# A change to a kernel

A Trainium2 kernel in raw Bass. Each change is traced through the code before it is run; then its result is given, and at the end why.

## The inputs

From the reference program:

~~~python
D_MODEL = 1024
BATCH = 1
SEQ = 256
DEPTH = 2
N_META = 16
LRU_WIDTH = D_MODEL
LRU_HEADS = 4
LRU_BLOCK = LRU_WIDTH // LRU_HEADS
LRU_C = 8.0
CONV_WIDTH = 4
GDN_HEADS = 8
GDN_HEAD_DIM = 128
GDN_WIDTH = GDN_HEADS * GDN_HEAD_DIM
GDN_CHUNK = 64
AB_SPLITS = (LRU_WIDTH, 2 * LRU_WIDTH, 2 * LRU_WIDTH + 3 * GDN_WIDTH,
             2 * LRU_WIDTH + 4 * GDN_WIDTH, 2 * LRU_WIDTH + 4 * GDN_WIDTH + GDN_HEADS)
AB_IN_COLS = 2 * LRU_WIDTH + 4 * GDN_WIDTH + 2 * GDN_HEADS
AB_MIX_WIDTH = LRU_WIDTH + GDN_WIDTH
S5_GROUP = 16
S5_STATE = 64
S5_GROUPS = D_MODEL // S5_GROUP
N_EXPERTS = 64
TOP_K = 8
N_GROUPS = 8
TOPK_GROUPS = 4
EXPERT_FF = 256
SHARED_FF = 256
ROUTED_SCALE = 2.5
ALPHA = (2.0 * DEPTH) ** 0.25
BETA = (8.0 * DEPTH) ** -0.25
N_EVEN = (DEPTH + 1) // 2
N_ODD = DEPTH // 2
LN_EPS = 1e-5
NORM_EPS = 1e-6
kernel_name = 'hybrid_rglru_gdn_s5_moe_deepnorm'
~~~

The reference program's inputs, by name, type and shape:

~~~text
x: float32 [1, 256, 1024]
meta_tokens: float32 [16, 1024]
ab_w_in: float32 [1, 1024, 6160]
ab_conv_w: float32 [1, 4, 1024]
ab_conv_b: float32 [1, 1024]
lru_w_r: float32 [1, 4, 256, 256]
lru_b_r: float32 [1, 1024]
lru_w_i: float32 [1, 4, 256, 256]
lru_b_i: float32 [1, 1024]
lru_lambda: float32 [1, 1024]
gdn_conv_w: float32 [1, 4, 3072]
gdn_a_log: float32 [1, 8]
gdn_dt_bias: float32 [1, 8]
gdn_norm_w: float32 [1, 128]
ab_w_out: float32 [1, 2048, 1024]
s5_lambda_re: float32 [1, 64, 64]
s5_lambda_im: float32 [1, 64, 64]
s5_log_dt: float32 [1, 64]
s5_b_re: float32 [1, 64, 64, 16]
s5_b_im: float32 [1, 64, 64, 16]
s5_c_re: float32 [1, 64, 16, 64]
s5_c_im: float32 [1, 64, 16, 64]
s5_d: float32 [1, 1024]
s5_w_out: float32 [1, 1024, 2048]
moe_w_router: float32 [2, 1024, 64]
moe_router_bias: float32 [2, 64]
moe_w_gate: float32 [2, 64, 1024, 256]
moe_w_up: float32 [2, 64, 1024, 256]
moe_w_down: float32 [2, 64, 256, 1024]
moe_shared_w_gate: float32 [2, 1024, 256]
moe_shared_w_up: float32 [2, 1024, 256]
moe_shared_w_down: float32 [2, 256, 1024]
ln_mix_g: float32 [2, 1024]
ln_mix_b: float32 [2, 1024]
ln_ffn_g: float32 [2, 1024]
ln_ffn_b: float32 [2, 1024]
~~~

## The kernel

This version passes the check below. Parts that the changes do not touch are left out, as marked.

~~~python
import math
from contextlib import ExitStack
import numpy as np
import concourse.bass as bass
from concourse import mybir
ALU = mybir.AluOpType
ACT = mybir.ActivationFunctionType
AX_X = mybir.AxisListType.X
F32 = mybir.dt.float32
I32 = mybir.dt.int32
U32 = mybir.dt.uint32
P = 128
D = 1024
META = 16
SEQ = 256
T = META + SEQ
DC = D // P
DEPTH = 2
ALPHA = (2.0 * DEPTH) ** 0.25
LN_EPS = 1e-5
# ... lines 21 to 32 left out
S5_TILES = 32
# ... lines 34 to 36 left out
E = 64
# ... lines 38 to 43 left out
GATE_UP = 2 * D * FF // P
# ... lines 45 to 69 left out
def view(t, at, *dims):
    flat, names = t[:, at:at + math.prod(dims)], "abcd"[:len(dims)]
    if len(dims) == 1:
        return flat
    return flat.rearrange(f"p ({' '.join(names)}) -> p {' '.join(names)}", **dict(zip(names, dims)))
# ... lines 75 to 83 left out
        self.eng, self.sem, self.n = eng, sem, 0
# ... lines 85 to 90 left out
        self.nc, self.prefix, self.held = nc, prefix, []
# ... lines 92 to 103 left out
    link(v.scalar_tensor_tensor(out=w, in0=w, scalar=2.0, in1=e, op0=ALU.mult, op1=ALU.mult))
# ... lines 105 to 110 left out
        link(v.scalar_tensor_tensor(out=out, in0=out, scalar=log1p_coef(k), in1=w2, op0=ALU.add, op1=ALU.mult))
def log1p_end(v, link, out, w):
    link(v.scalar_tensor_tensor(out=out, in0=out, scalar=1.0, in1=w, op0=ALU.add, op1=ALU.mult))
def in_projection(nc, k, ctx, mem):
# ... lines 115 to 120 left out
    hT, ring, ones = mem["hT"], mem["dense"], mem["ones"]
    with ExitStack() as inner:
        sem = inner.enter_context(Signals(nc))
        upper, low = mem["upper"], mem["route_consts"]
        cin = view(low, 2 * DC * STATES + STEP * 2 * S5_TILES, 4, T + CONV - 1)
        ps, sums = mem["bank"][0:4], mem["bank"][4:6]
        sq = inner.enter_context(nc.sbuf_tensor("qk_squares", [P, 2, T], F32))
        nrm = inner.enter_context(nc.sbuf_tensor("qk_norms", [P, 2, T], F32))
        small = inner.enter_context(nc.sbuf_tensor("decay_scratch", [BD_ROWS, 5, T], F32))
# ... lines 130 to 133 left out
        beta, G, c8, eps = mem["beta_G"][0:HEADS], mem["beta_G"][decay_rows], mem["c8"], mem["eps"]
        logit, keys, gb, kb_o, sel8 = bd[decay_rows], qkv[:, 0:DC, :], mem["gb"], mem["kb_o"], mem["sel8"]
        decayed, s_bc, s_gb, s_kb = sem("decays_done"), sem("bcast_ready"), sem("g_rows_done"), sem("kb_done")
        squared, summed, rooted, normed = sem("qk_squared"), sem("qk_summed"), sem("qk_rooted"), sem("qk_normed")
        decay_in, decay_exp, act_step = sem("decay_in"), sem("decay_exp"), sem("inproj_act_step")
        loaded, h_loaded = sem("inproj_loaded"), [sem(f"h_pair{i}_loaded") for i in range(4)]
# ... lines 140 to 146 left out
        powers, turned, moved = sem("s5_powers_done"), sem("s5_coefs_turned"), sem("s5_coefs_moved")
# ... lines 148 to 327 left out
            def _(pool):
                link = Chain(pool, prep_step).done
                link(pool.memset(smem["s5_out"][:], 0.0))
                pool.wait_ge(angles, 3)
                pool.wait_ge(sines, 4)
                pool.wait_ge(coefs, 1)
                s5_powers(pool, link, smem, powers)
                pool.wait_ge(raw_loaded, 48)
                s5_output_weights(pool, link, k, smem)
                s5_tables(pool, link, k, smem)
                pool.wait_ge(spread, 16 * 8)
                pool.wait_ge(kept, 16)
                s5_input_weights(pool, link, k, smem)
                pool.wait_ge(mem["cw_stored"], 16 * (STEP + 1))
                for p in range(2):
                    pool.wait_ge(mem["fed_stored"][p], 16 * (STEP // 2))
                pool.wait_ge(mem["turns_stored"], 16)
# ... lines 345 to 403 left out
def group_mixers(nc, k, ctx, mem):
    qkv, xa, y, ring = mem["qkv"], mem["xa"], mem["y"], mem["dense"]
    ident, ident2, offmask, causal = mem["ident"], mem["ident2"], mem["offmask"], mem["causal"]
# ... lines 407 to 410 left out
    with ExitStack() as inner:
        sem = inner.enter_context(Signals(nc))
        sb = lambda name, shape: inner.enter_context(nc.sbuf_tensor(name, shape, F32))
        bank = mem["bank"]
# ... lines 415 to 419 left out
        LT = view(mem["route_consts"], 0, 5, 4, P)
# ... lines 421 to 423 left out
        near, Yn = (sb(n, [P, 4, 4, HALF]) for n in ("L_near", "Y_near"))
# ... lines 425 to 433 left out
# ... lines 434 to 446 stand in the diff
# ... lines 447 to 471 left out
        with nc.Block(no_gpsimd_drain=True) as block:
            @block.sync
            def _(sp):
                sp.dma_start(ring[:, 1], w_out[0][:, :, BLOCK:]).then_inc(w_out_ready[1][0], 16)
                spread_s5_inputs(sp, k, mem)
                sp.wait_ge(s_lg, 16)
                sp.dma_start(ring[:, 0], w_out[0][:, :, 0:BLOCK]).then_inc(w_out_ready[0][0], 16)
                def second_half(half):
                    sp.wait_ge(half_used[half], 1)
                    sp.dma_start(ring[:, half], w_out[1][:, :, half * BLOCK:(half + 1) * BLOCK]).then_inc(
                        w_out_ready[half][1], 16)
                sp.wait_ge(s_o, 6)
                load_gate_up(sp, k, mem, 0, 0, 0)
                load_router(sp, k, mem, 0)
                for name in EXPERT_CONSTS:
                    sp.dma_start(mem[name][:], k[name]).then_inc(mem["expert_consts"], 16)
                second_half(0)
                load_gate_up(sp, k, mem, 0, 1, 1)
                load_gate_up(sp, k, mem, 0, 2, 2)
                second_half(1)
                load_gate_up(sp, k, mem, 0, 3, 3)
                for j in range(FIXED):
                    load_down(sp, k, mem, 0, j, j)
                sp.wait_ge(projected, DC + 4)
                load_shared_gate_up(sp, k, mem, 0)
            @block.tensor
            def _(pe):
# ... lines 499 to 703 left out
                    project(m, 0)
# ... lines 705 to 719 stand in the diff
                    act.wait_ge(s_lg, i + 1)
                    act.activation(gates[:, i, :], bank[2 + i % 2][:, 0:T], ACT.Sigmoid,
                                   bias=mem["lru_b"][:, i:i + 1]).then_inc(s_gate, 1)
# ... lines 723 to 732 left out
                for c in range(DC):
                    act.wait_ge(s_u, c + 1)
                    act.activation(lru_t[:, c, :], gates[:, c, :], ACT.Tanh, scale=c8[:, c:c + 1]).then_inc(s_th, 1)
# ... lines 736 to 748 left out
                def roots(i):
# ... lines 750 to 757 left out
                    act.activation(o_rt[0:n, cc, hs], o_sq[0:n, cc, hs], ACT.Sqrt, scale=1.0 / P,
                                   bias=mem["eps"][0:n, 0:1]).then_inc(s_rt, 1)
                for i, (lv, s) in enumerate(work):
# ... lines 761 to 769 left out
                    act.copy(T1[rows, i % 2, cols], bank[i % 2][rows, cols]).then_inc(s_t1c, 1)
                    if i % 3 == 0 and i < 3 * DC:
                        c = i // 3
                        act.activation(lru_sq[:, c, :], gates[:, c, :], ACT.Square).then_inc(s_sq, 1)
                    if i % 3 == 0 and 0 < i <= 3 * DC:
                        c = i // 3 - 1
                        act.wait_ge(s_m, c + 1)
                        act.activation(lru_t[:, c, :], lru_t[:, c, :], ACT.Sqrt, scale=-1.0).then_inc(s_sqrt, 1)
# ... lines 778 to 781 left out
                for i in range(2, 6, 2):
                    values_in(i)
# ... lines 784 to 789 stand in the diff
                pool.wait_ge(mem["consts_loaded"], 16 * 11)
                pool.wait_ge(s_gate, 16)
                for c in range(DC):
                    pool.tensor_tensor(gates[:, DC + c, :], gates[:, DC + c, :], xa[:, c, :], ALU.mult).then_inc(s_u, 1)
                for s, (cc, h0, nh) in enumerate(SETS):
                    n = CHUNKS[cc][1]
                    pool.wait_ge(s_dexp, s + 1)
                    d = LT[0:n, s].rearrange("p a b -> p (a b)")[:, 0:nh * n].rearrange("p (h t) -> p h t", h=nh)
                    pool.tensor_tensor(d, d, causal[0:n, 0:n].unsqueeze(1).broadcast_to([n, nh, n]),
                                       ALU.mult).then_inc(s_mask, 1)
                pool.wait_ge(s_lt, 10)
                for mi, (lv, s) in enumerate(masked):
                    nh, w = heads(s), width(s)
                    if mi >= AHEAD:
                        i = place[masked[mi - AHEAD]]
                        pool.wait_ge(s_t1, i + 1)
                        if masked[mi - AHEAD][0] == 0:
                            pool.wait_ge(s_x2, 2 * (i + 1))
                    rows = slice(0, P) if s < 4 else slice(0, META)
                    src = near[:, s] if s < 4 else LT[rows, 4].rearrange("p a b -> p (a b)")[:, 0:nh * w].rearrange(
                        "p (h t) -> p h t", h=nh)
                    o = LTo[rows, mi % AHEAD, 0:nh * w].rearrange("p (h t) -> p h t", h=nh)
                    pool.tensor_tensor(o, src, offmask[rows, lv, 0:w].unsqueeze(1).broadcast_to([rows.stop, nh, w]),
                                       ALU.mult).then_inc(s_lto, 1)
# ... lines 814 to 819 stand in the diff
# ... lines 820 to 823 left out
                for q, dst in enumerate((colg, colb)):
                    src = bank[q][:, 0:3 * HEADS].rearrange("p (c h) -> p c h", c=3)
                    link(dve.tensor_copy(dst[0:META, 0, :], src[0:META, 0, :]))
                    dve.tensor_copy(dst[:, 1:3, :], src[:, 1:3, :]).then_inc(s_colc, 1)
# ... lines 828 to 831 left out
                dve.tensor_tensor(kd[:], egl[:], colg[:], ALU.subtract).then_inc(s_kdx, 1)
                for s, (cc, h0, nh) in enumerate(SETS):
                    t0, n = CHUNKS[cc]
# ... lines 835 to 844 left out
                for i in range(12):
                    cc, q, half = i // 4, i // 2 % 2, i % 2
                    t0, n = CHUNKS[cc]
# ... lines 848 to 964 left out
                def residual(m, q):
                    n = q * DC + m
                    dve.wait_ge(projected, n + 1)
                    src = bank[(2, 3, 0, 1)[m % (4 if q else 2)]][:, 0:T]
# ... lines 969 to 995 left out
# ... lines 996 to 1001 stand in the diff
    if s < 4:
        return mem["experts"][:, s, 0:GATE_UP], mem["experts"][:, s, GATE_UP:]
    if s == 4:
        return dense[:, 0:GATE_UP], dense[:, GATE_UP:size]
    return mem["gate_up_5"][:], dense[:, size:size + FC * D]
# ... lines 1007 to 1015 left out
def load_router(sp, k, mem, layer):
    loaded = mem["router_loaded"]
# ... lines 1018 to 1022 left out
    w_gu, _ = shared_weights(mem)
# ... lines 1024 to 1027 left out
    _, w_dn = shared_weights(mem)
# ... lines 1029 to 1037 left out
def load_first_experts(sp, k, mem, layer, js=range(FIXED)):
# ... lines 1039 to 1042 left out
def layer_norm(mem, sem, sb):
    hN, acc, ones, ln, eps = mem["hT"], mem["acc"], mem["ones"], mem["ln_par"], mem["eps"]
    sums, sqs = mem["bank"][0:2]
    sq, mean, rstd = sb("ln_sq", [P, DC, T]), sb("ln_mean", [P, T]), sb("ln_rstd", [P, T])
    meaned, centred, squared, sq_summed, logged, rooted, scaled, out = (sem(f"ln_{n}") for n in (
        "meaned", "centred", "squared", "sq_summed", "logged", "rooted", "scaled", "out"))
# ... lines 1049 to 1053 left out
    def scalar(act):
# ... lines 1055 to 1061 left out
        for c in range(DC):
            gain, shift = (ln[:, (2 + i) * DC + c:(2 + i) * DC + c + 1] for i in range(2))
            act.wait_ge(scaled, c + 1)
            act.activation(hN[:, c, :], hN[:, c, :], ACT.Identity, scale=gain, bias=shift).then_inc(out, 1)
    def vector(dve):
        dve.tensor_scalar(mean[:], sums[:, 0:T], 1.0 / D, None, ALU.mult).then_inc(meaned, 1)
        dve.wait_ge(meaned, 1)
        for c in range(DC):
            dve.tensor_tensor(hN[:, c, :], acc[:, c, :], mean[:], ALU.subtract).then_inc(centred, 1)
        dve.wait_ge(rooted, 1)
        for c in range(DC):
            dve.tensor_tensor(hN[:, c, :], hN[:, c, :], rstd[:], ALU.mult).then_inc(scaled, 1)
# ... lines 1074 to 1076 left out
def expert_exchange(nc, mem, layer, held):
    W = T - first_token(layer)
    sem = held.enter_context(Signals(nc, f"x{layer}_"))
    sb = lambda name, shape, dt=F32: held.enter_context(nc.sbuf_tensor(f"x{layer}_{name}", shape, dt))
    ex = {"xg": sb("xg", [P, 2, D]), "selw": sb("selw", [P, AHEAD, P]), "gsb": sb("gsb", [P, 2, W]), "hit": sb("hit", [P, W]),
          "sg": sb("sg", [P, 4, W]), "idf": sb("idf", [P, 1]), "idx": sb("idx", [P, 4, 1], I32)}
    for name in ("xg_zero", "going", "unit_selected", "rows_broadcast", "gates_in", "scatter_ready", "index_summed",
                 "index_ready"):
# ... lines 1085 to 1092 stand in the diff
def shared_half(pe, mem, ex, hN, bank, j, cs=range(DC)):
    q, m = divmod(j, FC)
    W, w_gu = hN.shape[-1], shared_weights(mem)[0]
    for c in cs:
        mm = pe.matmul(bank[:, 0:W], w_gu[:, c, q * FF + m * P:q * FF + (m + 1) * P], hN[:, c, :],
# ... lines 1098 to 1103 left out
def shared_gate(dve, mem, ex, banks, m, W):
    dve.wait_ge(ex["sh_act"], m + 1)
    dve.wait_ge(ex["sh_gu"], FC + m + 1)
    held = mem["shared_act"][:, m, 0:W]
# ... lines 1108 to 1136 left out
def gather(pool, mem, ex, i):
    pool.wait_ge(ex["index_ready"], i + 1)
    pool.sem_inc(ex["going"], 1)
    pool.indirect_dma_start(
# ... lines 1141 to 1146 stand in the diff
    hN, ident, pg, ones, ln, eps = mem["hT"][:, :, first:], mem["ident"], mem["pg"], mem["ones"], mem["ln_par"], mem["eps"]
    with ExitStack() as inner:
# ... lines 1149 to 1167 stand in the diff
        m8 = sb("m8", [P, NT * GROUPS, 8])
        gs, rk, gm = (sb(n, [P, NT, GROUPS]) for n in ("gs", "rk", "gm"))
        cmp, eq = sb("cmp", [P, NT * GROUPS, GROUPS]), sb("eq", [P, NT * GROUPS, GROUPS])
        t8, ws = sb("t8", [P, NT, 8]), sb("ws", [P, NT])
# ... lines 1172 to 1176 left out
        key_off, number, ranks, twice, extras = (sort[:, a:b] for a, b in (
# ... lines 1178 to 1188 stand in the diff
            "keys_ready", "keys_spread", "ranks_ready", "sorted", "count_ready"))
        warmed, ordered = sem("table_held"), sem("order_ready")
        gain = lambda c: ln[:, 4 * layer * DC + c:4 * layer * DC + c + 1]
        shift = lambda c: ln[:, (4 * layer + 1) * DC + c:(4 * layer + 1) * DC + c + 1]
        with nc.Block(no_gpsimd_drain=True) as block:
            @block.sync
            def _(sp):
                if layer > 0:
                    load_shared_gate_up(sp, k, mem, layer)
                load_shared_down(sp, k, mem, layer)
                sp.wait_ge(ordered, 1)
                load_expert(sp, k, mem, layer, RING - 1)
# ... lines 1201 to 1209 stand in the diff
                pool.wait_ge(stored, 16 * sum(len(token_tiles(la)) for la in range(layer + 1)))
                pool.wait_ge(ex["xg_zero"], 1)
                for i in range(2):
# ... lines 1213 to 1241 stand in the diff
                    mm.then_inc(rows_t, 1)
                for i in range(2 * NT):
                    turn_rows(i)
                pe.wait_ge(selected, 1)
                for tt, (t0, n) in enumerate(tiles):
                    mm = pe.matmul(rank_ps[0:E, 0:W], sel[0:n, tt, :], after[0:n, tt, 0:W],
# ... lines 1248 to 1254 stand in the diff
                pe.wait_ge(placed, 2)
                pe.wait_ge(rows_c, 2 * NT)
# ... lines 1257 to 1260 left out
                pe.matmul(key_ps[0:E, 0:E], ones[0:E, 0:E], keys[:], start=True, stop=True).then_inc(spread, 1)
# ... lines 1262 to 1269 left out
                for j in range(1, ahead):
                    if j == 3:
                        pe.wait_ge(maxed, 1)
                    shared_half(pe, mem, ex, hN, sh_ps[j], j)
            @block.scalar
            def _(act):
# ... lines 1276 to 1290 stand in the diff
                        for c in range(4 * half, 4 * half + 4):
                            normal(c)
                    n = tiles[tt][1]
                    act.wait_ge(rows_t, i + 1)
                    src = row_ps[i][0:n, :].rearrange("p (c q r) -> p c q r", c=4, r=DC)
                    dst = row_tile(tt)[0:n].rearrange("p (r c q) -> p c q r", r=DC, c=DC)[:, 4 * half:4 * half + 4]
                    act.copy(dst, src).then_inc(rows_c, 1)
                act.wait_ge(ranked, 2)
                act.copy(maskT[:], both_ps[0:E, 0:W]).then_inc(masked, 1)
                act.copy(pg[E:, 0:W], both_ps[E:, 0:W]).then_inc(placed, 1)
# ... lines 1301 to 1304 left out
            @block.vector
# ... lines 1306 to 1332 stand in the diff
                link(dve.tensor_tensor(gsf, m8[:, :, 0], m8[:, :, 1], ALU.add))
                a = gs[:].unsqueeze(2).broadcast_to([P, NT, GROUPS, GROUPS])
                b = gs[:].unsqueeze(3).broadcast_to([P, NT, GROUPS, GROUPS])
                each = lambda t: t[:].rearrange("p (t i) j -> p t i j", t=NT)
# ... lines 1337 to 1348 left out
                for tt in range(NT):
                    ins = dve.max(out=t8[:, tt, :], in_=mb[:, tt, :])
                link(ins)
                for tt in range(NT):
                    ins = dve.match_replace(out=mr[:, tt, :], in_to_replace=t8[:, tt, :], in_values=mb[:, tt, :],
# ... lines 1354 to 1394 left out
def experts(nc, k, mem, layer, ex, out=None):
    acc, ident, pg = mem["acc"], mem["ident"], mem["pg"]
    shift, xg, sg = mem["unit_shift"], ex["xg"], ex["sg"]
    gate_in, idf_ok, gathered = ex["gates_in"], ex["index_summed"], ex["gathered"]
    first, last, N = first_token(layer), layer == DEPTH - 1, len(UNITS)
    W = T - first
    PIECES = 2 * FC if last else DC
    rows, total = rows_of(mem["acc"], 2), rows_of(mem["hT"], 2)
    with ExitStack() as inner:
        sem = inner.enter_context(Signals(nc, f"e{layer}_"))
        sb = lambda name, shape, dt=F32: inner.enter_context(nc.sbuf_tensor(f"e{layer}_{name}", shape, dt))
        bank = mem["bank"]
# ... lines 1407 to 1412 left out
        hN, shared_act = mem["hT"][:, :, first:], mem["shared_act"][:, :, 0:W]
        _, sh_down_w = shared_weights(mem)
        stored = mem["rows_stored"]
        turned, ev0, ev1 = sem("turned"), sem("turned_in_a"), sem("turned_in_b")
# ... lines 1417 to 1431 left out
            def _(sp):
                if not last:
                    load_gate_up(sp, k, mem, layer, expert_at(sp, mem, FIXED), FIXED)
                for i, stream in enumerate(UNITS):
                    following = [j + RING for j in stream if j + RING < E]
                    if following:
                        sp.wait_ge(gu, i + 1)
                    for n, j in enumerate(following):
                        load_gate_up(sp, k, mem, layer, expert_at(sp, mem, j), j)
                        if i == 1 and n == 1 and last:
                            sp.wait_ge(ex["sh_gu"], 2 * FC)
                            load_gate_up(sp, k, mem, layer, expert_at(sp, mem, FIXED), FIXED)
                        if i == 2 and n == 1:
                            sp.wait_ge(sh_dn, PIECES)
                            load_down(sp, k, mem, layer, expert_at(sp, mem, FIXED), FIXED)
                    if following:
                        sp.wait_ge(dn, i + 1)
                    for j in following:
                        load_down(sp, k, mem, layer, expert_at(sp, mem, j), j)
                if not last:
                    sp.wait_ge(dn, N - 1)
                    load_near(sp, k, mem)
                if last:
                    final["loads"](sp, gu, N - 1)
                rounds["sync"](sp, rounds["longest"](sp))
                if last:
                    final["sync"](sp)
            @block.gpsimd
            def _(pool):
                for i in range(2, N):
                    pool.wait_ge(turned, i - 1)
                    gather(pool, mem, ex, i)
                rounds["pool"](pool, rounds["longest"](pool))
# ... lines 1465 to 1511 left out
                def column_sum(m):
                    pe.wait_ge(addd, (N - 1) * PIECES + m + 1)
                    mm = pe.matmul(t0b[:, 0:W], mem["ones"][:], acc[:, m, 0:W], start=(m == 0), stop=(m == DC - 1))
                    if m == DC - 1:
                        mm.then_inc(summed, 1)
# ... lines 1517 to 1705 left out
    neg_mean, var, std, rstd = (small[:, 2 * i:2 * i + 2] for i in range(4))
    affine = mem["dense"][:].rearrange("p i c n -> p (i c n)")[:, 0:2 * D].rearrange("p (i d) -> p i d", i=2)
    centred_rows, squares = xg, xgT[:].rearrange("p i c n -> p i (c n)")
    table_held, affine_in, centre, spread, rooted, scaled, ready, stored = (sem(n) for n in (
        "root_held", "final_affine_in", "row_means", "row_squares", "row_deviations", "rows_centred", "rows_ready", "out_stored"))
# ... lines 1711 to 1752 left out
    acc, ident, pg, base, slot_id, tok = (mem[n] for n in ("acc", "ident", "pg", "pair_base", "slot_id", "tok"))
    bank, xg, xgT, selw, basew, gsb, hit, sg, idf, idx, sl, ac, aT, ys, gu_w, dn_w = (buf[n] for n in (
        "bank", "xg", "xgT", "selw", "basew", "gsb", "hit", "sg", "idf", "idx", "sl", "ac", "aT", "ys", "gu_w", "dn_w"))
    t0b, t1b, gub, atb, y0b, y1b, c0b, c1b = bank
    W, last = T - first_token(layer), layer == DEPTH - 1
# ... lines 1758 to 1760 left out
    turned, in_a, in_b, gu, silu, mul, at, ate = (sem(f"round_{n}") for n in (
        "turned", "turned_in_a", "turned_in_b", "gate_up", "silu", "gated", "act_turned", "act_in"))
    resummed = sem("round_rows_summed")
    dn, y_a, y_b, combined, added = (sem(f"round_{n}") for n in ("down", "y_in_a", "y_in_b", "combined", "added"))
# ... lines 1765 to 1910 left out
    link(dve.scalar_tensor_tensor(out=r, in0=ku, scalar=-C1, in1=th, op0=ALU.mult, op1=ALU.add))
    link(dve.scalar_tensor_tensor(out=r, in0=ku, scalar=-C2, in1=r, op0=ALU.mult, op1=ALU.add))
    link(dve.scalar_tensor_tensor(out=r, in0=ku, scalar=-C3, in1=r, op0=ALU.mult, op1=ALU.add))
# ... lines 1914 to 1962 left out
        ins = s5_product(pool, link, mem, c(i), c(0), a(i - 1))
# ... lines 1964 to 1972 left out
    stored = mem["cw_stored"]
# ... lines 1974 to 1996 left out
    wide, br, fed, stored = mem["s5_wide"], mem["s5_br"], mem["s5_fed"], mem["fed_stored"]
# ... lines 1998 to 2049 left out
def s5_buffers(ctx, nc, mem):
    sb = lambda name, shape: ctx.enter_context(nc.sbuf_tensor(f"s5_{name}", shape, F32))
# ... lines 2052 to 2057 left out
    mem["s5"] |= {n: ctx.enter_context(nc.semaphore(f"s5_{n}")) for n in (
# ... lines 2059 to 2064 left out
    for i, src in enumerate((k["s5_cb_dram"], k["s5_c0"], k["s5_cw_dram"][0], k["s5_cw_dram"][1])):
# ... lines 2066 to 2081 left out
    s5, held = mem["s5"], near_weights(mem)
# ... lines 2083 to 2106 left out
def s5_mixer(nc, k, mem, ex, buffers):
    hT, ring = mem["hT"], mem["dense"]
    with ExitStack() as outer:
        first = first_token(DEPTH - 1)
        W, FS = T - first, first // STEP
        hN = hT[:, :, first:]
# ... lines 2113 to 2116 left out
        with ExitStack() as inner:
            sem = inner.enter_context(Signals(nc, "s5_"))
            sb = lambda name, shape, dt=F32: inner.enter_context(nc.sbuf_tensor(f"s5_{name}", shape, dt))
# ... lines 2120 to 2136 left out
            with nc.Block(no_gpsimd_drain=True) as block:
                @block.gpsimd
                def _(pool):
                    s5_skip_terms(pool, mem)
                @block.sync
                def _(sp):
                    load_s5(sp, k, mem)
                    sp.wait_ge(s5["near_ready"], 1)
                    for b in range(2):
                        sp.dma_start(ring[:, b], w_out[:, :, b * BLOCK:(b + 1) * BLOCK]).then_inc(w_ready[b], 16)
# ... lines 2147 to 2192 left out
                def _(act):
                    norm["scalar"](act)
                    for a in range(DC):
                        act.wait_ge(yy, a + 1)
                        act.activation(yT[:, a, :], y_ps[a % R][:, FS:].rearrange("p n l -> p (n l)"),
                                       ACT.Gelu_apprx_tanh).then_inc(gel, 1)
                @block.vector
                def _(dve):
# ... lines 2201 to 2226 left out
                    def states(a):
# ... lines 2228 to 2232 left out
                        dve.tensor_tensor(out[:, 1], c[:, 1], s_[:, 0], ALU.subtract).then_inc(stated, 1)
# ... lines 2234 to 2240 left out
        buffers.close()
# ... lines 2242 to 2252 stand in the diff
                    for b in range(2, 4):
                        sp.wait_ge(proj, 4 * (b - 1))
                        sp.dma_start(ring[:, b % 2], w[:, :, b * BLOCK:(b + 1) * BLOCK]).then_inc(ready[b % 2], 16)
                    load_router(sp, k, mem, 1)
# ... lines 2257 to 2265 stand in the diff
                            pe.wait_ge(ready[b % 2], 16 * (b // 2 + 1))
                        if m >= 4:
                            pe.wait_ge(taken, m - 3)
                        for c in range(DC):
# ... lines 2270 to 2279 stand in the diff
                        act.wait_ge(proj, m + 1)
                        if m < DC:
                            act.copy(val[:, m, :], ps[m % 4][:, 0:W]).then_inc(taken, 1)
                        else:
# ... lines 2284 to 2289 stand in the diff
                        dve.wait_ge(taken, DC + m + 1)
                        dve.tensor_tensor(val[:, m, :], val[:, m, :], sig[:, m % 2, :], ALU.mult).then_inc(mul, 1)
# ... lines 2292 to 2297 stand in the diff
        sem = lambda name: ctx.enter_context(nc.semaphore(name))
        mem = {
# ... lines 2300 to 2306 stand in the diff
            "cw_stored": sem("s5_weights_stored"),
# ... lines 2308 to 2315 left out
        with nc.Block(no_gpsimd_drain=True) as block:
            @block.vector
            def _(dve):
                dve.memset(mem["ones"][:], 1.0).then_inc(ones_set, 1)
# ... lines 2320 to 2326 left out
        with ExitStack() as mix:
            msb = lambda name, shape, dt=F32: mix.enter_context(nc.sbuf_tensor(name, shape, dt))
            mem |= {
# ... lines 2330 to 2337 left out
                "lru_w_ready": mix.enter_context(nc.semaphore("lru_w_ready")),
# ... lines 2339 to 2342 left out
            "acc": sb("acc", [P, DC, T]), "pg": sb("places_gates", [P, T]),
# ... lines 2344 to 2346 left out
        ex = ctx.enter_context(ExitStack())
# ... lines 2348 to 2374 left out
    ex = np.arange(E)
# ... lines 2376 to 2383 left out
        "ident": np.eye(P, dtype=f), "ident2": np.tile(np.eye(HALF, dtype=f), (2, 1)), "offmask": offmask,
        "causal": (i[None, :] >= i[:, None]).astype(f), "sel8": sel8,
        "eps": np.tile(np.array([[NORM_EPS, NORM_EPS * P, LN_EPS]], f), (P, 1)),
        "after": (t[None, None, :] > tile_tok[:, :, None]).astype(f),
# ... lines 2388 to 2421 left out
    ln = []
    for layer in range(DEPTH):
# ... lines 2424 to 2468 left out
~~~

## The check

Each version is built for the chip and then run in the instruction-level simulator with its race detector on. The run must end, and the outputs must be finite and agree with the reference within bounds. A version can fail by a data race, a semaphore race, a deadlock, NaN or inf, wrong values, a read of memory that it has not written, or a refusal by the build. The simulator fills memory that was never written with NaN and refuses most reads of bytes that still belong to an earlier tile.

## Change 1, to the kernel above

~~~diff
--- before.py
+++ after.py
@@ -434,13 +434,15 @@
         flat_values = values.rearrange("p h t -> p (h t)")
         S = flat_values[:, 0:HEADS * P].rearrange("p (h d) -> p h d", h=HEADS)
         vn = flat_values[:, HEADS * P:HEADS * P + 2 * BLOCK].rearrange("p (i n) -> p i n", i=2)
-        junk = Yn[:].rearrange("p s h t -> p (s h t)")[:, 0:P]
+        spare = Yn[:].rearrange("p s h t -> p (s h t)")
+        junk, squares = spare[:, 0:P], view(spare, P, 2, T)
         colg, colb, kd, egl, nbeg = (sb(n, [P, 3, HEADS]) for n in ("colg", "colb", "kd", "egl", "nbeg"))
         c8, hT, norm_w = mem["c8"], mem["hT"], mem["norm_w"]
         beta, G = mem["beta_G"][0:HEADS], mem["beta_G"][DECAY_ROW:BD_ROWS]
         w_out = k["w_out"].rearrange("(q c p) n -> q p c n", q=2, p=P)
         w_out_ready = [[sem(f"w_out_{half}_{q}_ready") for q in ("lru", "delta")] for half in "ab"]
         projected, added = sem("out_projected"), sem("out_added")
+        squared, tallied = sem("tile_squared"), sem("tile_tallied")
         half_used = [sem("w_out_lru_a_used"), sem("w_out_lru_b_used")]
         s_lg, s_gate = sem("lru_gates_ready"), sem("gates_done")
         act_step, dve_step, pool_step = sem("act_step"), sem("dve_step"), sem("pool_step")
@@ -705,15 +707,12 @@
                 turn(4)
                 turn(5)
                 pe.wait_ge(s_of, 6)
-                def column_sum(m):
-                    pe.wait_ge(added, DC + m + 1)
-                    pe.matmul(bank[4][:, 0:T], mem["ones"][:], hT[:, m, :], start=(m == 0), stop=(m == DC - 1))
                 for m in range(DC):
                     project(m, 1)
-                    if m >= 2:
-                        column_sum(m - 2)
-                column_sum(DC - 2)
-                column_sum(DC - 1)
+                    if m == 5:
+                        sum_router(pe, mem, 0)
+                    if m == 6:
+                        spread_bias(pe, mem, 0)
             @block.scalar
             def _(act):
                 for i in range(16):
@@ -784,6 +783,11 @@
                     values_in(i + 1)
                     roots(i)
                     roots(i + 1)
+                for m in range(DC):
+                    act.wait_ge(added, DC + m + 1)
+                    square_tile(act, mem, squares, squared, tallied, m, T)
+                    if m == 5:
+                        keep_router(act, mem, 0)
             @block.gpsimd
             def _(pool):
                 pool.memset(Y[:], 0.0).then_inc(s_zero, 1)
@@ -814,6 +818,7 @@
                 for c in range(DC):
                     pool.wait_ge(s_scan, c + 1)
                     pool.tensor_tensor(y[:, c, :], y[:, c, :], xa[:, c, :], ALU.mult).then_inc(s_y, 1)
+                weigh_router(pool, mem, 0)
             @block.vector
             def _(dve):
                 step = Chain(dve, dve_step)
@@ -996,6 +1001,10 @@
                 gate_rows(5)
                 for m in range(DC):
                     residual(m, 1)
+                    if m >= 2:
+                        tally(dve, mem, squares, squared, tallied, m - 1, T)
+                dve.wait_ge(added, 2 * DC)
+                tally(dve, mem, squares, squared, tallied, DC - 1, T)
 def expert_slot(mem, j):
     s, dense = j % RING, mem["dense"][:].rearrange("p i c n -> p (i c n)")
     size = 3 * D * FF // P
@@ -1085,8 +1094,6 @@
         ex[name] = sem(name)
     ex["gathered"] = [sem("gathered_even"), sem("gathered_odd")]
     ex["sh_gu"], ex["sh_act"], ex["sh_mul"] = sem("sh_gate_up"), sem("sh_silu"), sem("sh_gated")
-    if layer == DEPTH - 1:
-        mem["gate_up_5"] = sb("gate_up_5", [P, GATE_UP])
     return ex
 def halves_ahead(layer):
     return 1 if layer == DEPTH - 1 else 2 * FC
@@ -1141,6 +1148,44 @@
         out=ex["xg"][:, i % 2, :], out_offset=None, in_=mem["rows_dram"],
         in_offset=bass.IndirectOffsetOnAxis(ap=ex["idx"][:, i % 4, :], axis=0),
         bounds_check=T - 1, oob_is_err=False).then_inc(ex["gathered"][i % 2], 16)
+def routing_scratch(mem, NT):
+    held = mem["gate_up_5"]
+    return {"wg": view(held, 0, DC, E), "wg_sum": view(held, DC * E, E), "diag": view(held, (DC + 1) * E, NT, P),
+            "scores": view(held, (DC + 1) * E + 3 * P, NT, E), "bias_row": held[0:1, (DC + 4) * E + 3 * P:(DC + 5) * E + 3 * P],
+            "bias": view(held, (DC + 5) * E + 3 * P, E)}
+def weigh_router(pool, mem, layer):
+    gains = mem["ln_par"][:, 4 * layer * DC:(4 * layer + 1) * DC]
+    pool.wait_ge(mem["router_loaded"], 64 * (layer + 1))
+    pool.tensor_tensor(routing_scratch(mem, 2)["wg"], mem["router_w"][:], gains.unsqueeze(2).broadcast_to([P, DC, E]),
+                       ALU.mult).then_inc(mem["router_weighed"], 1)
+def sum_router(pe, mem, layer):
+    wg, out = routing_scratch(mem, 2)["wg"], mem["bank"][7]
+    pe.wait_ge(mem["router_weighed"], layer + 1)
+    for c in range(DC):
+        pe.matmul(out[:, E:2 * E], mem["ones"][:], wg[:, c, :], start=(c == 0), stop=(c == DC - 1))
+    for c in range(DC):
+        shift = mem["ln_par"][:, (4 * layer + 1) * DC + c:(4 * layer + 1) * DC + c + 1]
+        mm = pe.matmul(out[0:1, 2 * E:3 * E], shift, mem["router_w"][:, c, :], start=(c == 0), stop=(c == DC - 1))
+    mm.then_inc(mem["router_summed"], 1)
+def keep_router(act, mem, layer):
+    held, src = routing_scratch(mem, 2), mem["bank"][7]
+    act.wait_ge(mem["router_summed"], layer + 1)
+    act.activation(held["wg_sum"], src[:, E:2 * E], ACT.Identity, scale=-1.0 / D).then_inc(mem["router_kept"], 1)
+    act.copy(held["bias_row"], src[0:1, 2 * E:3 * E]).then_inc(mem["router_kept"], 1)
+def spread_bias(pe, mem, layer):
+    pe.wait_ge(mem["router_kept"], 2 * (layer + 1))
+    pe.matmul(mem["bank"][7][:, 0:E], mem["ones"][0:1, :], routing_scratch(mem, 2)["bias_row"], start=True, stop=True)
+def tally(dve, mem, squares, squared, tallied, m, W):
+    sums, sqs, hN = mem["token_sums"][:, 0, 0:W], mem["token_sums"][:, 1, 0:W], mem["hT"][:, :, T - W:]
+    if m > 1:
+        dve.wait_ge(tallied, 2 * (m - 1))
+    dve.tensor_tensor(sums, hN[:, 0, :] if m == 1 else sums, hN[:, m, :], ALU.add).then_inc(tallied, 1)
+    dve.wait_ge(squared, m + 1)
+    dve.tensor_tensor(sqs, squares[:, 0, :] if m == 1 else sqs, squares[:, m % 2, :], ALU.add).then_inc(tallied, 1)
+def square_tile(act, mem, squares, squared, tallied, m, W):
+    if m >= 2:
+        act.wait_ge(tallied, 2 * max(m - 2, 1))
+    act.activation(squares[:, m % 2, :], mem["hT"][:, m, T - W:], ACT.Square).then_inc(squared, 1)
 def norm_and_route(nc, k, mem, layer, ex):
     first, tiles = first_token(layer), token_tiles(layer)
     W, NT = T - first, len(tiles)
@@ -1149,19 +1194,18 @@
         sem = inner.enter_context(Signals(nc, f"r{layer}_"))
         sb = lambda name, shape, dt=F32: inner.enter_context(nc.sbuf_tensor(f"r{layer}_{name}", shape, dt))
         bank = mem["bank"]
-        sums, sqs, lg_ps, bias_ps, sc_ps, rank_ps, both_ps = (bank[b] for b in (4, 5, 6, 7, 0, 5, 3))
+        mean_ps, stat_ps, lg_ps, bias_ps, rstd_ps, rank_ps, both_ps = (bank[b] for b in (4, 5, 6, 7, 0, 5, 6))
         row_ps = [bank[b] for b in (1, 2, 3, 7, 1, 2)]
         sh_ps = [bank[b] for b in (6, 4, 5, 3)]
         spread_ps = ((bank[1], bank[2]), (bank[7], bank[0]))
         key_ps, sort_ps = bank[5], bank[3]
-        sq, mean, rstd = mem["acc"][:, :, 0:W], sb("mean", [P, W]), sb("rstd", [P, W])
+        sums, sqs = mem["token_sums"][:, 0, 0:W], mem["token_sums"][:, 1, 0:W]
         rows = rows_of(mem["acc"], 2)
         tail = sb("rows_tail", [META, D]) if NT > 2 else None
         row_tile = lambda tt: rows[:, tt, :] if tt < 2 else tail[:]
-        wr, rb, after, lower = (mem[n] for n in ("router_w", "router_b", "after", "lower"))
-        wg = sb("wg", [P, DC, E]) if layer == DEPTH - 1 else view(mem["gate_up_5"], 0, DC, E)
-        lgT = sb("logits", [E, W]) if layer == DEPTH - 1 else mem["gate_up_5"][0:E, DC * E:DC * E + W]
-        bias = sb("logit_bias", [E, 1])
+        rb, after, lower = (mem[n] for n in ("router_b", "after", "lower"))
+        wg, wg_sum, diag, sc, bias = (routing_scratch(mem, NT)[n] for n in ("wg", "wg_sum", "diag", "scores", "bias"))
+        neg_mean, mean_sq, var, rstd = (sb(n, [P, NT]) for n in ("neg_mean", "mean_sq", "var", "rstd"))
         bi, mb, mr = (sb(n, [P, NT, E]) for n in ("bi", "mb", "mr"))
         sg2 = sb("sel_gates", [P, NT, 2, E])
         sel, gt = sg2[:, :, 0, :], sg2[:, :, 1, :]
@@ -1178,11 +1222,11 @@
             (0, 1), (1, 2), (2, 2 + E), (2 + E, 2 + E + P), (2 + E + P, 2 + 2 * E + P)))
         ahead, warm = halves_ahead(layer), sb("warm", [1, 1])
         loaded, gu_ready = mem["router_loaded"], mem["shared_gate_up_ready"]
-        meaned, centred, squared, sq_summed, sd_ready, rooted, scaled, out = (sem(n) for n in (
-            "meaned", "centred", "squared", "sq_summed", "deviation", "rooted", "scaled", "normed"))
-        weighed, biased, bias_in, logits, logit_in, scored = (sem(n) for n in (
-            "weights_scaled", "bias_summed", "bias_in", "logits_summed", "logits_scaled", "scored"))
-        score_turned, rows_t, rows_c, stored = sem("scores_turned"), sem("rows_turned"), sem("rows_copied"), mem["rows_stored"]
+        totalled, mean_in, varied, rooted, centred, scaled, out = (sem(n) for n in (
+            "token_totals", "means_spread", "variance", "rooted", "centred", "scaled", "normed"))
+        biased, logits, logit_in, scored, turned, rstd_in = (sem(n) for n in (
+            "bias_in", "logits_summed", "logits_scaled", "scored", "roots_on_diagonal", "roots_spread"))
+        rows_t, rows_c, stored = sem("rows_turned"), sem("rows_copied"), mem["rows_stored"]
         step_s, selected, gated, ranked, masked, placed = (sem(n) for n in (
             "step", "selected", "gated", "ranked", "mask_in", "placed"))
         keyed, spread, placed_by, sorted_, maxed = (sem(n) for n in (
@@ -1201,9 +1245,6 @@
             @block.gpsimd
             def _(pool):
                 pool.memset(ex["xg"][:], 0.0).then_inc(ex["xg_zero"], 1)
-                pool.wait_ge(loaded, 64 * (layer + 1))
-                pool.tensor_tensor(wg[:], wr[:], ln[:, 4 * layer * DC:(4 * layer + 1) * DC].unsqueeze(2).broadcast_to(
-                    [P, DC, E]), ALU.mult).then_inc(weighed, 1)
                 for tt, (t0, n) in enumerate(tiles):
                     pool.wait_ge(rows_c, NT + tt + 1)
                     pool.dma_start(mem["rows_dram"][t0:t0 + n, :], row_tile(tt)[0:n]).then_inc(stored, 16)
@@ -1213,29 +1254,26 @@
                     gather(pool, mem, ex, i)
             @block.tensor
             def _(pe):
-                for c in range(DC):
-                    pe.wait_ge(squared, c + 1)
-                    mm = pe.matmul(sqs[:, 0:W], ones[:], sq[:, c, :], start=(c == 0), stop=(c == DC - 1))
-                mm.then_inc(sq_summed, 1)
-                pe.wait_ge(weighed, 1)
-                for c in range(DC):
-                    mm = pe.matmul(lg_ps[0:E, 0:W], wg[:, c, :], hN[:, c, :], start=(c == 0), stop=(c == DC - 1))
+                for tt, (t0, n) in enumerate(tiles):
+                    pe.matmul(stat_ps[0:n, tt:tt + 1], sums[:, t0:t0 + n], ones[:, 0:1], start=True, stop=True)
+                    mm = pe.matmul(stat_ps[0:n, NT + tt:NT + tt + 1], sqs[:, t0:t0 + n], ones[:, 0:1], start=True, stop=True)
+                mm.then_inc(totalled, 1)
+                pe.matmul(mean_ps[:, 0:W], ones[:], sums, start=True, stop=True).then_inc(mean_in, 1)
+                for tt, (t0, n) in enumerate(tiles):
+                    for c in range(DC):
+                        pe.matmul(lg_ps[0:n, tt * E:(tt + 1) * E], hN[:, c, t0:t0 + n], wg[:, c, :], start=(c == 0),
+                                  stop=False)
+                    mm = pe.matmul(lg_ps[0:n, tt * E:(tt + 1) * E], sums[:, t0:t0 + n], wg_sum, start=False, stop=True)
                 mm.then_inc(logits, 1)
-                pe.wait_ge(loaded, 64 * (layer + 1))
-                for c in range(DC):
-                    mm = pe.matmul(bias_ps[0:E, 0:1], wr[:, c, :], shift(c), start=(c == 0), stop=(c == DC - 1))
-                mm.then_inc(biased, 1)
-                pe.wait_ge(scored, 1)
+                pe.wait_ge(turned, 1)
                 for tt, (t0, n) in enumerate(tiles):
-                    mm = pe.transpose(sc_ps[0:n, tt * E:(tt + 1) * E], lgT[:, t0:t0 + n], ident[0:E, 0:E])
-                mm.then_inc(score_turned, 1)
+                    mm = pe.matmul(rstd_ps[:, t0:t0 + n], ones[0:n, :], diag[0:n, tt, 0:n], start=True, stop=True)
+                mm.then_inc(rstd_in, 1)
                 def turn_rows(i):
                     half, tt = divmod(i, NT)
                     t0, n = tiles[tt]
                     pe.wait_ge(out, 4 * half + 4)
-                    if i == 3:
-                        pe.wait_ge(bias_in, 1)
-                    elif i >= 4:
+                    if i >= 4:
                         pe.wait_ge(rows_c, i - 3)
                     for c in range(4):
                         mm = pe.transpose(row_ps[i][0:n, c * P:(c + 1) * P], hN[:, 4 * half + c, t0:t0 + n], ident[:])
@@ -1248,7 +1286,6 @@
                                    start=(tt == 0), stop=(tt == NT - 1))
                 mm.then_inc(ranked, 1)
                 pe.wait_ge(gated, 1)
-                pe.wait_ge(rows_c, 3)
                 for tt, (t0, n) in enumerate(tiles):
                     mm = pe.transpose(both_ps[:, t0:t0 + n], sg2[0:n, tt].rearrange("p q e -> p (q e)"), ident[0:n, 0:n])
                 mm.then_inc(ranked, 1)
@@ -1276,15 +1313,14 @@
                 def normal(c):
                     act.wait_ge(scaled, c + 1)
                     act.activation(hN[:, c, :], hN[:, c, :], ACT.Identity, scale=gain(c), bias=shift(c)).then_inc(out, 1)
-                for c in range(DC):
-                    act.wait_ge(centred, c + 1)
-                    act.activation(sq[:, c, :], hN[:, c, :], ACT.Square).then_inc(squared, 1)
-                act.wait_ge(sq_summed, 1)
-                act.activation(rstd[:], sqs[:, 0:W], ACT.Sqrt, scale=1.0 / D, bias=eps[:, 2:3]).then_inc(sd_ready, 1)
+                act.activation(warm[:], eps[0:1, 0:1], ACT.Sqrt).then_inc(warmed, 1)
+                act.copy(bias, bias_ps[:, 0:E]).then_inc(biased, 1)
+                act.wait_ge(varied, 1)
+                act.activation(var[:], var[:], ACT.Sqrt).then_inc(rooted, 1)
+                act.wait_ge(warmed, 1)
                 act.activation(warm[:], eps[0:1, 0:1], ACT.Sigmoid).then_inc(warmed, 1)
                 act.wait_ge(logit_in, 1)
-                act.wait_ge(bias_in, 1)
-                act.activation(lgT[:], lgT[:], ACT.Sigmoid, bias=bias[:, 0:1]).then_inc(scored, 1)
+                act.activation(sc, sc, ACT.Sigmoid).then_inc(scored, 1)
                 for i in range(2 * NT):
                     half, tt = divmod(i, NT)
                     if tt == 0:
@@ -1306,27 +1342,43 @@
             def _(dve):
                 step = Chain(dve, step_s)
                 link = step.done
-                dve.tensor_scalar(mean[:], sums[:, 0:W], 1.0 / D, None, ALU.mult).then_inc(meaned, 1)
-                dve.wait_ge(meaned, 1)
-                for c in range(DC):
-                    dve.tensor_tensor(hN[:, c, :], hN[:, c, :], mean[:], ALU.subtract).then_inc(centred, 1)
+                dve.wait_ge(totalled, 1)
+                link(dve.tensor_scalar(neg_mean[:], stat_ps[:, 0:NT], -1.0 / D, None, ALU.mult))
+                link(dve.tensor_tensor(mean_sq[:], neg_mean[:], neg_mean[:], ALU.mult))
+                link(dve.scalar_tensor_tensor(out=var[:], in0=stat_ps[:, NT:2 * NT], scalar=1.0 / D, in1=mean_sq[:],
+                                              op0=ALU.mult, op1=ALU.subtract))
+                dve.tensor_scalar(var[:], var[:], 0.0, LN_EPS, ALU.max, ALU.add).then_inc(varied, 1)
+                dve.wait_ge(rooted, 1)
+                link(dve.reciprocal(rstd[:], var[:]))
+                for tt, (t0, n) in enumerate(tiles):
+                    ins = dve.tensor_scalar(diag[0:n, tt, 0:n], ident[0:n, 0:n], rstd[0:n, tt:tt + 1], None, ALU.mult)
+                ins.then_inc(turned, 1)
+                dve.wait_ge(biased, 1)
+                dve.wait_ge(logits, 1)
+                for tt, (t0, n) in enumerate(tiles):
+                    ins = dve.scalar_tensor_tensor(out=sc[0:n, tt, :], in0=lg_ps[0:n, tt * E:(tt + 1) * E],
+                                                   scalar=rstd[0:n, tt:tt + 1], in1=bias[0:n, :], op0=ALU.mult,
+                                                   op1=ALU.add)
+                ins.then_inc(logit_in, 1)
+                def centre(c):
+                    dve.scalar_tensor_tensor(out=hN[:, c, :], in0=mean_ps[:, 0:W], scalar=-1.0 / D, in1=hN[:, c, :],
+                                             op0=ALU.mult, op1=ALU.add).then_inc(centred, 1)
                 def scale(c):
-                    dve.tensor_tensor(hN[:, c, :], hN[:, c, :], rstd[:], ALU.mult).then_inc(scaled, 1)
-                dve.wait_ge(sd_ready, 1)
-                dve.reciprocal(rstd[:], rstd[:]).then_inc(rooted, 1)
-                dve.wait_ge(rooted, 1)
-                dve.wait_ge(logits, 1)
-                dve.tensor_tensor(lgT[:], lg_ps[0:E, 0:W], rstd[0:E], ALU.mult).then_inc(logit_in, 1)
-                dve.wait_ge(biased, 1)
-                dve.tensor_copy(bias[:], bias_ps[0:E, 0:1]).then_inc(bias_in, 1)
+                    dve.wait_ge(centred, c + 1)
+                    dve.tensor_tensor(hN[:, c, :], hN[:, c, :], rstd_ps[:, 0:W], ALU.mult).then_inc(scaled, 1)
+                dve.wait_ge(mean_in, 1)
                 for c in range(0, 4):
-                    scale(c)
-                dve.wait_ge(score_turned, 1)
-                sc = sc_ps[:, 0:NT * E].rearrange("p (t e) -> p t e", t=NT)
+                    centre(c)
+                dve.wait_ge(scored, 1)
                 link(dve.tensor_tensor(bi[:], sc, rb[:].unsqueeze(1).broadcast_to([P, NT, E]), ALU.add))
                 for i in range(NT * GROUPS):
                     ins = dve.max(out=m8[:, i, :], in_=bi[:, i // GROUPS, (i % GROUPS) * 8:(i % GROUPS + 1) * 8])
                 link(ins)
+                dve.wait_ge(rstd_in, 1)
+                for c in range(0, 4):
+                    scale(c)
+                for c in range(4, DC):
+                    centre(c)
                 for c in range(4, DC):
                     scale(c)
                 gsf = gs[:].rearrange("p t g -> p (t g)")
@@ -2242,11 +2294,14 @@
         with ExitStack() as inner:
             sem = glu
             mem["experts"] = ex.enter_context(nc.sbuf_tensor("experts1", [P, 4, 3 * D * FF // P], F32))
-            ps, sums = mem["bank"][0:4], mem["bank"][4]
+            mem["gate_up_5"] = ex.enter_context(nc.sbuf_tensor("gate_up_5", [P, GATE_UP], F32))
+            ps = mem["bank"][0:4]
+            squares = inner.enter_context(nc.sbuf_tensor("glu_squares", [P, 2, W], F32))
             val = inner.enter_context(nc.sbuf_tensor("glu_val", [P, DC, W], F32))
             sig = inner.enter_context(nc.sbuf_tensor("glu_sig", [P, 2, W], F32))
             ready, w = w_ready, w_out
             proj, taken, mul, added = sem("proj"), sem("taken"), sem("mul"), sem("added")
+            squared, tallied = sem("tile_squared"), sem("tile_tallied")
             with nc.Block(no_gpsimd_drain=True) as block:
                 @block.sync
                 def _(sp):
@@ -2257,9 +2312,6 @@
                     load_first_experts(sp, k, mem, 1)
                 @block.tensor
                 def _(pe):
-                    def column_sum(m):
-                        pe.wait_ge(added, m + 1)
-                        pe.matmul(sums[:, 0:W], mem["ones"][:], hN[:, m, :], start=(m == 0), stop=(m == DC - 1))
                     for m in range(2 * DC):
                         b = m // 4
                         if m % 4 == 0:
@@ -2270,10 +2322,13 @@
                             mm = pe.matmul(ps[m % 4][:, 0:W], ring[:, b % 2, c, (m % 4) * P:(m % 4 + 1) * P],
                                            yT[:, c, :], start=(c == 0), stop=(c == DC - 1))
                         mm.then_inc(proj, 1)
-                        if m >= DC + 2:
-                            column_sum(m - DC - 2)
-                    column_sum(DC - 2)
-                    column_sum(DC - 1)
+                        if m == 2 * DC - 3:
+                            sum_router(pe, mem, 1)
+                        if m == 2 * DC - 2:
+                            spread_bias(pe, mem, 1)
+                @block.gpsimd
+                def _(pool):
+                    weigh_router(pool, mem, 1)
                 @block.scalar
                 def _(act):
                     for m in range(2 * DC):
@@ -2284,6 +2339,13 @@
                             if m >= DC + 2:
                                 act.wait_ge(mul, m - DC - 1)
                             act.activation(sig[:, m % 2, :], ps[m % 4][:, 0:W], ACT.Sigmoid).then_inc(taken, 1)
+                            if m > DC:
+                                act.wait_ge(added, m - DC)
+                                square_tile(act, mem, squares, squared, tallied, m - DC - 1, W)
+                        if m == 2 * DC - 3:
+                            keep_router(act, mem, 1)
+                    act.wait_ge(added, DC)
+                    square_tile(act, mem, squares, squared, tallied, DC - 1, W)
                 @block.vector
                 def _(dve):
                     for m in range(DC):
@@ -2292,6 +2354,10 @@
                         dve.wait_ge(mul, m + 1)
                         dve.scalar_tensor_tensor(out=hN[:, m, :], in0=hN[:, m, :], scalar=ALPHA, in1=val[:, m, :],
                                                  op0=ALU.mult, op1=ALU.add).then_inc(added, 1)
+                        if m >= 2:
+                            tally(dve, mem, squares, squared, tallied, m - 1, W)
+                    dve.wait_ge(added, DC)
+                    tally(dve, mem, squares, squared, tallied, DC - 1, W)
 def trunk(nc, k, out, phases=4):
     with ExitStack() as ctx:
         sb = lambda name, shape, dt=F32: ctx.enter_context(nc.sbuf_tensor(name, shape, dt))
@@ -2300,7 +2366,8 @@
             "hT": sb("hT", [P, DC, T]), "dense": sb("dense_ring", [P, 2, DC, BLOCK]),
             "ident": sb("ident", [P, P]), "ones": sb("ones", [P, P]), "eps": sb("eps", [P, 3]),
             "ln_par": sb("ln_par", [P, 8 * DC]), "s5_d": sb("s5_d", [P, DC]),
-            "s5_rho": sb("s5_rho", [P, S5_TILES]),
+            "s5_rho": sb("s5_rho", [P, S5_TILES]), "token_sums": sb("token_sums", [P, 2, T]),
+            "router_weighed": sem("router_weighed"), "router_summed": sem("router_summed"), "router_kept": sem("router_kept"),
             "consts_loaded": sem("consts_loaded"), "rows_stored": sem("rows_stored"), "expert_consts": sem("expert_consts_loaded"),
             "router_loaded": sem("router_loaded"), "shared_gate_up_ready": sem("shared_gate_up_ready"),
             "shared_down_ready": sem("shared_down_ready"),
~~~

### Trace

1. Hunks in order.
 - group_mixers setup: `squares = view(spare, P, 2, T)` in `Yn`; semaphores `squared`, `tallied`.
 - group_mixers PE: `column_sum` (bank 4) goes; `sum_router` and `spread_bias` (bank 7) come at m = 5, 6.
 - ACT, Pool, DVE: `square_tile`/`keep_router`, `weigh_router`, `tally`.
 - expert_exchange: the layer-1 `gate_up_5` allocation goes.
 - New helpers: views of `gate_up_5`, semaphores `router_*`.
 - norm_and_route: banks renamed (mean 4, stat 5, logits 6, bias 7, rstd 0, both 6), scores now in SBUF, PE/ACT/DVE rewritten, Pool weighing removed.
 - GLU: `gate_up_5`, `glu_squares`, the same helpers.
 - trunk: `token_sums` and three semaphores.

2. Views. `Yn` holds 4*4*64 = 1024 floats per partition, and `squares` takes 128..672. In `gate_up_5` (4096 floats): wg 0..512, wg_sum 512..576, diag 576..960 for NT = 3, scores 960..1152, bias_row 1152..1216, bias 1216..1280. Nothing overlaps. Is `Yn` still live when ACT writes it? The first `square_tile` waits `added` >= DC + 1, behind `pe.wait_ge(s_of, 6)` and the first delta projection. No later use of `Yn` is printed.

3. Tally counts. `tally(m)` leaves `tallied` at 2m. `square_tile(2)` reuses slot 0 and waits 2, so tally(1) has read tile 0. `square_tile(3)` waits 2, again tally(1). `square_tile(7)` waits 10, tally(5). The two slots are safe. In the GLU, ACT at m = 11 squares tile 2 and needs tally(1), issued after add(2), which needs the sigmoid of m = 10, already issued. At the tail both engines do tile 7 after `added` = DC. No cycle.

4. Is `hT[:, m]` ready on DVE when tally(m) reads it? For m > 1, `dve.wait_ge(tallied, 2 * (m - 1))` waits for the second add of tally(m-1), issued after residual(m), so the write is covered. In the GLU, tally(1) follows `dve.wait_ge(mul, m + 1)` for m = 2, a product issued after add(1). In group_mixers tally(1) has only residual(2) in front of it. The Trainium skill's VectorE page says a same-engine read-after-write needs a semaphore, or one intervening op as measured. The rest of `residual` is left out, so this is a possible race, not a shown one.

5. Router helpers. Pool waits `router_loaded` 64 or 128; PE waits `router_weighed` 1 or 2; ACT waits `router_summed`; PE waits `router_kept` 2 or 4. Layer 0: PE at m = 5 waits for Pool, which depends on scans and on the SP load queued after `s_o`, before `second_half`. ACT's keep follows square(5), which needs `added` DC+6 and tally(3); residual(5) needs only project(5), already issued. PE at m = 6 then proceeds. Layer 1 at m = 13 and 14 has the same shape. Bank 7's two groups run one after the other, so the second `start` clears bits of a finished group only; `spread_bias` writes after ACT's reads. Earlier users of bank 7 in group_mixers are left out.

6. Arithmetic. `sums.T @ wg_sum` adds -(total/D)*colsum, that is, minus mean times column sum. Multiplied by rstd, plus the shift row, this is the logit. The mean matmul gives totals on every partition, and `centre` scales by -1/D. Variance is E[x²] - mean², clamped, plus eps. It agrees with layer norm.

7. Banks in norm_and_route. Bank 7: ACT copies bias before any `normal`; `turn_rows(3)` waits `out` 4 or 8, later on ACT's FIFO, so the lost `bias_in` wait is covered. Bank 6: DVE reads logits before `scored`; `both_ps` is written after `gated`. `sh_ps[0]` is bank 6 too, and no half is printed before `pe.wait_ge(placed, 2)`; the call for j = 0 is left out. Bank 5: rank matmuls follow `selected`, past the stat reads. Banks 4 and 0: the DVE reads precede the selection. `centre` writes `hN` after `dve.wait_ge(logits, 1)`, so PE has finished reading it. Each DVE instruction takes at most one PSUM tensor input. All legal.

8. `warmed` now reaches 1 at Sqrt and 2 at Sigmoid; `act.wait_ge(warmed, 1)` orders the two writes of `warm`. No later use is printed.

9. Partial tiles. Layer 0 has T = 272: two tiles of 128 and one of 16, since `tail` is `[META, D]` for tt = 2. `stat_ps[:, 0:NT]` is read on 128 partitions, while column 2 was written on 0..15. Bank 5 served as `sums` in in_projection, so stale values are probably there; the clamp keeps the variance nonnegative, and only `rstd[0:n]` is used.

10. The same question for `sc`. The only printed writer is `out=sc[0:n, tt, :]`, with n = 128, 128, 16. Next, `act.activation(sc, sc, ACT.Sigmoid)` reads `[P, 3, 64]`, so partitions 16..127 of tile 2, floats 1088..1152, are read without this code writing them. Then `bi`, `dve.max` and the rest run on all P partitions. Formerly these reads came from `sc_ps` in PSUM, bank 0, which `project` had filled. Now the bytes are in `gate_up_5`.

11. Who could have written floats 1088..1152 there? Printed layer-0 writers before this: wg (0..512), wg_sum (512..576), bias_row on partition 0 (1152..1216), bias (1216..1280), diag (to 960). Expert loads before it cover j = 0..3, in `experts`; slot 5 is loaded only after `sp.wait_ge(ordered, 1)`. No memset that names `gate_up_5` is printed. Layer 0's `gate_up_5` is allocated in left-out lines; a scratch use of those bytes earlier would supply finite values, but none is shown. In layer 1, W = 256 and both tiles are full, so `sc` is covered.

12. Space. `token_sums` adds 2176 bytes, and the GLU now holds `gate_up_5` and 2 KiB of squares while norm_and_route sheds buffers. The total cannot be formed from the printed lines.

13. Weighing. Semaphore counts, banks and arithmetic close. Two openings remain: tally(1)'s read in group_mixers, possible only, and the Sigmoid over unwritten rows of tile 2, which by the printed writers happens on every schedule in layer 0, unless older scratch filled those bytes. The forecast is a read of never-written memory at `act.activation(sc, sc, ACT.Sigmoid)`, with real doubt because the allocation is not visible.

Verdict before the run: it reads memory that it has not written, or goes out of bounds (chance of passing: 42 in 100).

### Result

The version failed with a data race.

~~~text
RaceCondition: Single-core race (core 0)
READ(hT) without proper synchronization with prior op WRITE(hT) which is DVE instruction #392, but this READ is only synchronized with DVE instructions through #391.
Prior Instruction I-4073 : DVE TensorTensor wait:S[out_projected]>=9 out=[dt.float32@hT_set:[[2176, 128], [1, 272]]] in=[dt.float32@hT_set:[[2176, 128], [1, 272]], dt.float32@banks_set+1024:[[4096, 128], [1, 272]]] op=AluOpType.add  update:S[out_added]++1
Current Instruction I-4078 : DVE TensorTensor out=[dt.float32@token_sums_set:[[544, 128], [1, 272]]] in=[dt.float32@hT_set:[[2176, 128], [1, 272]], dt.float32@hT_set+272:[[2176, 128], [1, 272]]] op=AluOpType.add  update:S[tile_tallied]++1
~~~

## Trying a fix

Step 4 found this: I-4078 is `tally`(1) in group_mixers, and I-4073, DVE instruction #392, is residual(0, 1), with `out_projected` >= 9. The repair must supply `out_added` >= DC + 2 before `tally`(1); the GLU's `mul` wait already covers its copy.

~~~diff
--- before.py
+++ after.py
@@ -1003,4 +1003,5 @@
                     residual(m, 1)
                     if m >= 2:
+                        dve.wait_ge(added, DC + m)
                         tally(dve, mem, squares, squared, tallied, m - 1, T)
                 dve.wait_ge(added, 2 * DC)
~~~

At m = 2 the wait asks for DC + 2, which covers the writes of tiles 0 and 1. Every counted increment is issued earlier on DVE, so no cycle arises, and the later increment follows the counted ones. No space is added. The risk is a hidden fault: the layer-0 Sigmoid over rows 16..127 of tile 2 in `gate_up_5`, or an earlier user of bank 7. Both rest on left-out lines, so passing is only moderately likely. Chance of passing: 62 in 100.

The patched version passed the check.

The pass confirms that the `added` wait in group_mixers supplies the missing edge, and that the GLU needs none; the patched version was not run on a chip. The patch cures the fault. Only the wait at m = 2 is needed: from m = 3 on, the `tallied` wait inside `tally` already covers the tile that it reads. Nothing of the change is given up. The forecast's doubts about the score rows and bank 7 rested on left-out lines, and neither stopped the check.

## Why change 1 failed

The deciding rule is the one on the Trainium skill's VectorE page: queue order does not make a same-engine read-after-write safe. At m = 1, `if m > 1:` skips the `tallied` wait. Before the change the sum ran on PE behind `pe.wait_ge(added, DC + m + 1)`.

Chip harm is not settled: the page says one intervening DVE operation removes the stale reads that it measured, and later residuals stand between here.

The trace in hindsight. Step 4 reached the place and the pair: "tally(1) has only residual(2) in front of it". It then closed on "a possible race, not a shown one", on the ground that the rest of `residual` is left out, and it cited the page's measurement about an intervening operation, which the checker does not accept in place of a wait. The printed code spoke against that: tally's first add waits for nothing at m = 1, and the last tally gets its own `dve.wait_ge(added, 2 * DC)`. The missing edge does not depend on timing, so step 13 ranked it too low.

Steps 10, 11 and 13 preferred the Sigmoid over rows 16 to 127 of the third score tile and made it the forecast, though with stated doubt about older data in those bytes. Those lines are unchanged in the patched version, so the check found no fatal unwritten read there; likely the bytes held earlier data, which no printed line shows. Step 4's account of the GLU was right: `dve.wait_ge(mul, m + 1)` already orders tile 1. Step 7 says that `turn_rows(3)` waits for `out` at 4 or 8; with NT = 3 and with NT = 2 `half` is 1 there, so the count is 8 in both layers. Its conclusion about the bias copy stands.

To carry over. When a read moves onto the engine that writes its operands, check the first trip of the new loop for a completion wait on those writes; a guard such as `if m > 1` can leave that trip with queue order alone.
